# A change to a kernel

A Trainium2 kernel in Tile. Each change is traced through the code before it is run; then its result is given, and at the end why.

## The reference

~~~python
import jax, jax.numpy as jnp
from jax import lax
import numpy as np
D_MODEL = 1024
BATCH = 1
SEQ = 2048
DEPTH = 1
CHUNK = 64
N_LEFT_CHUNKS = 8
A_HEADS = 8
A_HEAD_DIM = 64
A_WIDTH = A_HEADS * A_HEAD_DIM
REL_CLIP = 128
R_HEADS = 8
R_KEY_DIM = 64
R_VAL_DIM = 128
R_QK_WIDTH = R_HEADS * R_KEY_DIM
R_V_WIDTH = R_HEADS * R_VAL_DIM
ROPE_BASE = 10000.0
NORM_EPS = 1e-6
GN_EPS = 1e-5
NEG_INF = -1e30
IN_SPLITS = (A_WIDTH, A_WIDTH, A_WIDTH, A_WIDTH, R_QK_WIDTH, R_QK_WIDTH, R_V_WIDTH, R_V_WIDTH, D_MODEL, D_MODEL)
IN_WIDTH = 4 * A_WIDTH + 2 * R_QK_WIDTH + 2 * R_V_WIDTH + 2 * D_MODEL
kernel_name = "hybrid_chunk_attn_retention_gated"
def rms_norm(x, gain):
    xf = x.astype(jnp.float32)
    y = xf * lax.rsqrt(jnp.mean(xf * xf, axis=-1, keepdims=True) + NORM_EPS)
    return (y * gain.astype(jnp.float32)).astype(x.dtype)
def split_columns(proj):
    outs = []
    start = 0
    for width in IN_SPLITS:
        outs.append(proj[..., start:start + width])
        start += width
    return outs
def rotary(x, positions):
    half = x.shape[-1] // 2
    inv_freq = jnp.power(ROPE_BASE, -jnp.arange(half, dtype=jnp.float32) / half)
    ang = positions.astype(jnp.float32)[:, None] * inv_freq[None, :]
    cos = jnp.cos(ang)[None, :, None, :]
    sin = jnp.sin(ang)[None, :, None, :]
    x1 = x[..., :half].astype(jnp.float32)
    x2 = x[..., half:].astype(jnp.float32)
    out = jnp.concatenate([x1 * cos - x2 * sin, x1 * sin + x2 * cos], axis=-1)
    return out.astype(x.dtype)
def chunk_band_attention(q, k, v, rel_bias):
    B, S, H, d = q.shape
    n_chunks = S // CHUNK
    band = (N_LEFT_CHUNKS + 1) * CHUNK
    q_local = jnp.arange(CHUNK)
    p = jnp.arange(band)
    dist = q_local[:, None] + N_LEFT_CHUNKS * CHUNK - p[None, :]
    idx = jnp.clip(dist, -REL_CLIP, REL_CLIP) + REL_CLIP
    bias = rel_bias[:, idx].astype(jnp.float32)
    valid = (jnp.arange(n_chunks)[:, None] - N_LEFT_CHUNKS + p[None, :] // CHUNK) >= 0
    scale = d ** -0.5
    def one_sequence(args):
        qb, kb, vb = args
        qc = qb.reshape(n_chunks, CHUNK, H, d)
        pad = jnp.zeros((N_LEFT_CHUNKS, CHUNK, H, d), kb.dtype)
        kp = jnp.concatenate([pad, kb.reshape(n_chunks, CHUNK, H, d)], axis=0)
        vp = jnp.concatenate([pad, vb.reshape(n_chunks, CHUNK, H, d)], axis=0)
        k_band = jnp.concatenate([kp[i:i + n_chunks] for i in range(N_LEFT_CHUNKS + 1)], axis=1)
        v_band = jnp.concatenate([vp[i:i + n_chunks] for i in range(N_LEFT_CHUNKS + 1)], axis=1)
        s = jnp.einsum('nqhd,nkhd->nhqk', qc, k_band).astype(jnp.float32) * scale + bias[None]
        s = jnp.where(valid[:, None, None, :], s, NEG_INF)
        w = jax.nn.softmax(s, axis=-1).astype(vb.dtype)
        o = jnp.einsum('nhqk,nkhd->nqhd', w, v_band)
        return o.reshape(S, H, d)
    return lax.map(one_sequence, (q, k, v))
def retention_chunkwise(q, k, v, gn_gain):
    B, S, H, dk = q.shape
    dv = v.shape[-1]
    n_chunks = S // CHUNK
    log_gamma = jnp.log1p(-jnp.exp2(-5.0 - jnp.arange(H, dtype=jnp.float32)))
    j = jnp.arange(CHUNK, dtype=jnp.float32)
    intra_decay = jnp.exp(jnp.abs(j[:, None] - j[None, :])[None] * log_gamma[:, None, None])
    cross_decay = jnp.exp((j + 1.0)[None, :] * log_gamma[:, None])
    state_decay = jnp.exp((CHUNK - 1.0 - j)[None, :] * log_gamma[:, None])
    chunk_decay = jnp.exp(CHUNK * log_gamma)
    qc = q.reshape(B, n_chunks, CHUNK, H, dk) * (dk ** -0.5)
    kc = k.reshape(B, n_chunks, CHUNK, H, dk)
    vc = v.reshape(B, n_chunks, CHUNK, H, dv)
    s = jnp.einsum('bnqhd,bnkhd->bnhqk', qc, kc) * intra_decay
    o_intra = jnp.einsum('bnhqk,bnkhe->bnqhe', s, vc)
    kv = jnp.einsum('bnkhd,hk,bnkhe->nbhde', kc, state_decay, vc).astype(jnp.float32)
    def step(state, kv_n):
        return state * chunk_decay[None, :, None, None] + kv_n, state
    _, state_prev = lax.scan(step, jnp.zeros((B, H, dk, dv), jnp.float32), kv)
    o_cross = jnp.einsum('bnqhd,nbhde->bnqhe', qc, state_prev) * cross_decay.T[:, :, None]
    o = (o_intra + o_cross).astype(jnp.float32).reshape(B, S, H, dv)
    mean = jnp.mean(o, axis=-1, keepdims=True)
    var = jnp.mean(jnp.square(o - mean), axis=-1, keepdims=True)
    o = (o - mean) * lax.rsqrt(var + GN_EPS)
    o = o.reshape(B, S, H * dv) * gn_gain.astype(jnp.float32)
    return o.astype(v.dtype)
def setup_inputs(seed: int = 0) -> dict:
    key = jax.random.key(seed)
    ks = jax.random.split(key, 10)
    x = jax.random.normal(ks[0], (BATCH, SEQ, D_MODEL), jnp.float32)
    norm_gain = 1.0 + 0.01 * jax.random.normal(ks[1], (DEPTH, D_MODEL), jnp.float32)
    w_in = jax.random.normal(ks[2], (DEPTH, D_MODEL, IN_WIDTH), jnp.float32) * D_MODEL ** -0.5
    rel_bias = 0.5 * jax.random.normal(ks[3], (DEPTH, A_HEADS, 2 * REL_CLIP + 1), jnp.float32)
    gn_gain = 1.0 + 0.01 * jax.random.normal(ks[4], (DEPTH, R_V_WIDTH), jnp.float32)
    w_out_attn = jax.random.normal(ks[5], (DEPTH, A_WIDTH, D_MODEL), jnp.float32) * A_WIDTH ** -0.5
    w_out_ret = jax.random.normal(ks[6], (DEPTH, R_V_WIDTH, D_MODEL), jnp.float32) * R_V_WIDTH ** -0.5
    w_out = jax.random.normal(ks[7], (DEPTH, D_MODEL, D_MODEL), jnp.float32) * D_MODEL ** -0.5
    final_gain = 1.0 + 0.01 * jax.random.normal(ks[8], (D_MODEL,), jnp.float32)
    return {"x": x, "norm_gain": norm_gain, "w_in": w_in, "rel_bias": rel_bias,
            "gn_gain": gn_gain, "w_out_attn": w_out_attn, "w_out_ret": w_out_ret,
            "w_out": w_out, "final_gain": final_gain}
def reference(x, norm_gain, w_in, rel_bias, gn_gain, w_out_attn, w_out_ret, w_out, final_gain):
    B, S, _ = x.shape
    positions = jnp.arange(S)
    for l in range(DEPTH):
        h = rms_norm(x, norm_gain[l])
        proj = jnp.einsum('bsd,df->bsf', h, w_in[l])
        q_a, k_a, v_a, g_a, q_r, k_r, v_r, g_r, m_a, m_r = split_columns(proj)
        o_a = chunk_band_attention(q_a.reshape(B, S, A_HEADS, A_HEAD_DIM),
                                   k_a.reshape(B, S, A_HEADS, A_HEAD_DIM),
                                   v_a.reshape(B, S, A_HEADS, A_HEAD_DIM),
                                   rel_bias[l]).reshape(B, S, A_WIDTH)
        branch_a = jnp.einsum('bsf,fd->bsd', o_a * jax.nn.silu(g_a), w_out_attn[l])
        qr = rotary(q_r.reshape(B, S, R_HEADS, R_KEY_DIM), positions)
        kr = rotary(k_r.reshape(B, S, R_HEADS, R_KEY_DIM), positions)
        o_r = retention_chunkwise(qr, kr, v_r.reshape(B, S, R_HEADS, R_VAL_DIM), gn_gain[l])
        branch_r = jnp.einsum('bsf,fd->bsd', o_r * jax.nn.silu(g_r), w_out_ret[l])
        mixed = jax.nn.sigmoid(m_a) * branch_a + jax.nn.sigmoid(m_r) * branch_r
        x = x + jnp.einsum('bsd,de->bse', mixed, w_out[l]).astype(x.dtype)
    return rms_norm(x, final_gain)
_drawn_inputs = setup_inputs
def setup_inputs(seed=0):
    import zlib
    import numpy as np
    out = dict(_drawn_inputs(seed))
    spreads = {}
    factors = {'norm_gain': 7.951, 'rel_bias': 5.108, 'gn_gain': 8.0, 'final_gain': 5.996}
    for name, (base, spread) in spreads.items():
        noise = np.random.default_rng([zlib.crc32(name.encode()), seed]).standard_normal(out[name].shape)
        drawn = base * np.exp(spread * noise) if base else spread * noise
        out[name] = __import__('jax').numpy.asarray(drawn.astype(out[name].dtype))
    for name, factor in factors.items():
        out[name] = (out[name] * factor).astype(out[name].dtype)
    return out
~~~

## The kernel

This version passes the check below. Parts that the changes do not touch are left out, as marked.

~~~python
from collections import deque
from contextlib import ExitStack
import numpy as np
import concourse.bass as bass
import concourse.tile as tile
from concourse import mybir
from concourse._compat import with_exitstack
from concourse.masks import make_identity
F32 = mybir.dt.float32
F32R = mybir.dt.float32r
BF16 = mybir.dt.bfloat16
I32 = mybir.dt.int32
# ... lines 13 to 17 left out
P = 128
SEQ = 2048
DM = 1024
CHUNK = 64
HEADS = 8
HD = 64
DV = 128
B = 512
NB = SEQ // B
T = 256
WIN = 640
ROPE_BASE = 10000.0
NORM_EPS = 1e-6
GN_EPS = 1e-5
MASK = 1e30
RSQRT_MAGIC = 1597463007.0
C_QA, C_KA, C_VA, C_GA = 0, 512, 1024, 1536
C_QR, C_KR, C_VR, C_GR = 2048, 2560, 3072, 4096
C_MA, C_MR = 5120, 6144
# ... lines 37 to 43 stand in the diff
SUMS = 3
LO_LAG = 4
CS = 6
E_PROJ = 23
E_ATT = 16
E_RET = 22
E_MRG = 23
PR_BUFS = 4
ATT_FILLS = (1.0, 1.0)
PV_LAG = 3
RET_FILLS = (1.9, 2.2)
ROT_LATE = 10
# ... lines 56 to 63 stand in the diff
    ctx: ExitStack,
    tc: tile.TileContext,
    x: bass.AP,
    norm_gain: bass.AP,
    w_in: bass.AP,
    rel_rev: bass.AP,
    gn_gain: bass.AP,
# ... lines 71 to 80 left out
):
    nc = tc.nc
    gammas = [1.0 - 2.0 ** (-5.0 - h) for h in range(HEADS)]
    const = ctx.enter_context(tc.tile_pool(name="const", bufs=1))
    res = ctx.enter_context(tc.tile_pool(name="res", bufs=1))
    wp = ctx.enter_context(tc.tile_pool(name="wp", bufs=1))
# ... lines 87 to 91 left out
    def r32(ap):
        return ap.bitcast(F32)
    def ACC(name):
        return ps_acc.tile([P, 512], F32, tag="acc", name=name)
    def C(name, dt=F32):
        return wp.tile([P, 512], dt, tag="c", bufs=CS, name=name)
    def E(name, dt=F32, shape=(P, 512)):
        return epool[0].tile(list(shape), dt, tag="e", name=name)
    def TR(name):
        return xpool[0].tile([P, 512], F32, tag="tr", name=name)
    def D(name, shape, dt=F32):
        return dram.tile(list(shape), dt, name=name)
# ... lines 104 to 120 left out
    strict = [True]
    class Sometimes(Ordered):
        def __getattr__(self, name):
            return super().__getattr__(name) if strict[0] else getattr(self.engine, name)
    pe, act, dve, pool = Ordered(nc.tensor), Sometimes(nc.scalar), Sometimes(nc.vector), Sometimes(nc.gpsimd)
    dma = Ordered(nc.sync).dma_start
    ident = const.tile([P, P], F32, name="ident")
    make_identity(nc, ident)
    gn = const.tile([P, HEADS], F32, name="gn")
# ... lines 130 to 133 left out
    R = [
        [res.tile([P, 4, B], F32R, tag=f"r{m}{n}", name=f"r{m}{n}") for n in range(2)]
        for m in range(7)
    ]
    cscr = [D(f"cs_{m}", [4, P, B]) for m in range(7)]
    qascr = [[D(f"qas_{p}_{b}", [P, 2, 2, T], F32R) for b in range(NB)] for p in range(4)]
    kascr = [[D(f"kas_{h}_{b}", [P, B], F32R) for b in range(NB)] for h in range(HEADS)]
    vascr = [[D(f"vas_{h}_{b}", [P, B], F32R) for b in range(NB)] for h in range(HEADS)]
    krscr = [[D(f"krs_{c}_{b}", [2, 2, 4, 32, 2, T], F32R) for b in range(NB)] for c in range(2)]
    qrscr = [[D(f"qrs_{c}_{b}", [2, 4, 32, 2, 2, T], F32R) for b in range(NB)] for c in range(2)]
    kdscr = [[D(f"kds_{p}_{b}", [P, 2, 2, T], F32R) for b in range(NB)] for p in range(4)]
    vrscr = [[D(f"vrs_{h}_{b}", [P, 4, 2, DV], F32R) for b in range(NB)] for h in range(HEADS)]
    uascr = [[D(f"uas_{p}_{b}", [P, B]) for b in range(NB)] for p in range(4)]
# ... lines 147 to 153 stand in the diff
    mxscr = [D(f"mxs_{b}", [8, P, B]) for b in range(NB)]
    escr = D("escr", [HEADS, 768])
    stscr = [D(f"sts_{p}", [HD, 2 * DV]) for p in range(4)]
    rsscr = [D(f"rss_{s}", [32, B]) for s in range(2)]
    skscr = [D(f"sks_{p}", [P, 2 * DV], F32R) for p in range(4)]
    def rsqrt(v, y, tmp, hv):
        dve.tensor_scalar(tmp.bitcast(I32), v.bitcast(I32), 1, None, ALU.logical_shift_right)
        dve.tensor_scalar(
            y.bitcast(I32), tmp.bitcast(I32), -1.0, RSQRT_MAGIC, ALU.mult, ALU.add
        )
        dve.tensor_scalar(hv, v, -0.5, None, ALU.mult)
        if v.shape[-1] == 1:
            for _ in range(3):
                dve.scalar_tensor_tensor(tmp, y, hv, y, ALU.mult, ALU.mult)
                dve.scalar_tensor_tensor(y, tmp, 1.5, y, ALU.add, ALU.mult)
            return
        for _ in range(3):
            dve.tensor_tensor(tmp, y, hv, ALU.mult)
            dve.tensor_tensor(tmp, tmp, y, ALU.mult)
            dve.scalar_tensor_tensor(y, tmp, 1.5, y, ALU.add, ALU.mult)
    def split(dst_h, dst_l, src, eng=None):
        act.copy(dst_h, src)
        (eng or dve).tensor_tensor(dst_l, src, r32(dst_h), ALU.subtract)
    PRODUCTS = [(0, "b11", "x"), (4, "t2", "y"), (5, "t3", "v"), (1, "b21", "x"),
                (3, "t1", "z"), (2, "t4", "w"), (6, "b22", "z")]
    def to_parts(m, k, t, eng=None):
        split(R[m][0][:, k, :], R[m][1][:, k, :], t, eng)
    steps = [0]
# ... lines 182 to 188 left out
    def later(n, fn):
        order[0] += 1
        deferred.append((steps[0] + n, order[0], fn, free[0]))
        deferred.sort(key=lambda e: e[:2])
    def emit(at=0):
        _, _, fn, was = deferred.pop(at)
# ... lines 195 to 197 left out
    def put(lag, dst, src):
        later(lag, lambda: dma(dst, src))
# ... lines 200 to 204 left out
    class Chunk:
# ... lines 206 to 209 left out
        def load(self, js=None):
            self.raw = self.raw or []
            for j in range(self.job.kh) if js is None else js:
                raw = wp.tile([P, 4, T], F32, tag="raw", bufs=RAWS, name=f"raw_{self.job.name}_{self.c}_{j}")
                (dma if self.job.resident else act.dma_start)(raw, self.job.stream(self.c, j))
                self.raw.append(raw)
        def half(self, j, c):
            if self.job.paired[self.c]:
                return self.raw[j].rearrange("p k (i h c) -> p k h i c", i=4, h=2)[:, :, c]
            return self.raw[j][:, :, c * P:(c + 1) * P]
        def shaped(self, t):
            return t.rearrange("p k (i c) -> p k i c", i=4) if self.job.paired[self.c] else t
        def make(self, key, src, eng):
            name = f"{self.job.name}_{self.c}_{key}"
            ws = [wp.tile([P, 4, P], F32R, tag="p", bufs=PARTS, name=f"w{i}_{name}") for i in "hl"]
            wh, wl = (self.shaped(w) for w in ws)
            act.copy(wh, src)
            soon(LO_LAG if strict[0] else 0, lambda: eng.tensor_tensor(wl, src, r32(wh), ALU.subtract))
            self.parts[key] = ws
        def matmuls(self, o, ws, rs, start, stop):
            for k in range(4):
                mm = lambda a, b, first, last: pe.matmul(
                    o, a[:, k, :], b[:, k, :], start=first, stop=last, skip_group_check=True
                )
                mm(ws[0], rs[0], start and k == 0, False)
                mm(ws[0], rs[1], False, False)
                mm(ws[1], rs[0], False, stop and k == 3)
                if k < 3:
# ... lines 238 to 244 stand in the diff
    SUM_AT = {
        "p": {0: ("t1", "t2"), 4: ("t3",), 3: ("t4",)},
        "g": {0: ("t1", "t2"), 2: ("t3",), 6: ("t4",)},
# ... lines 248 to 254 stand in the diff
        "loose": {0: ("t1", "t2", "t3"), 3: ("t4",)},
    }
    class Strassen(Chunk):
        def sum(self, dst, one, two, ring=None):
            b = self.b
            if dst in b:
                return
            name = f"{dst}_{self.job.name}_{self.c}"
            t = wp.tile([P, 4, P], F32, tag="t", bufs=SUMS, name=name) if ring is None else \
                ring(name).rearrange("p (k c) -> p k c", k=4)
            b[dst] = self.shaped(t)
            pool.tensor_tensor(b[dst], b[one], b[two], ALU.subtract)
        def before(self):
# ... lines 268 to 275 stand in the diff
            for s in SUMS_OF:
                if s[0] in SUM_AT[self.job.orders[self.c] if strict[0] else "loose"].get(n, ()):
                    early = (self.c >= self.job.front or self.c == 0 and s[0] != "t4") and (
                        self.job.orders[self.c] != "h" or s[0] != "t3")
                    self.sum(*s, None if early else E)
        def prepare(self, n):
            self.sums(n)
            for s in SUMS_OF:
                if s[0] == PRODUCTS[n][1]:
                    self.sum(*s)
            late = pool if n in self.job.lo_pool else dve
            self.make(n, self.b[PRODUCTS[n][1]], late)
        def product(self, n):
            job = self.job
            m, _, bank = PRODUCTS[n]
            o = self.bank(bank)
            first = bank not in self.started
            self.started.add(bank)
            yield from self.matmuls(o, self.parts.pop(n), R[m], first, True)
            name = f"{job.name}_{self.c}"
            ps, done = self.ps, self.done
            done.add(n)
            if n == 0:
                self.u2 = C(f"u2_{name}")
                act.copy(self.u2, ps["x"])
            elif n == 1:
                dve.tensor_tensor(self.u2, ps["y"], self.u2, ALU.add)
# ... lines 303 to 317 left out
    class Plain(Chunk):
        def at(self, n):
# ... lines 320 to 333 left out
        def before(self, n):
            c, i, _ = self.at(n)
            self.got[c, i] = self.job.before(self.c, i, c)
    class Front(Chunk):
        def prepare(self, n):
# ... lines 339 to 342 left out
            ws = [R[m][part][:, slot, :].rearrange("p (k c) -> p k c", k=4) for part in range(2)]
            src = self.b[f"b{j + 1}{c + 1}"]
            act.copy(ws[0], src)
            dve.tensor_tensor(ws[1], src, r32(ws[0]), ALU.subtract)
            self.parts[j, c] = ws
        def product(self, n):
            i, j, c = n
            o = self.bank((i, c))
            yield from self.matmuls(o, self.parts[j, c], R[((0, 1), (6, 2))[i][j]], j == 0, j == 1)
            if j:
                self.job.epilogue(self.c, i, c, o, True)
    class Job:
        def __init__(self, name, n, stream, epilogue, lo_pool=(), kh=2, resident=None, before=None, front=0):
            self.name, self.kh, self.stream, self.epilogue = name, kh, stream, epilogue
            self.resident, self.lo_pool, self.before, self.front = resident, lo_pool, before, front
            self.paired = [False] * n
            self.when = 0 if not resident else 2 * (kh - 1)
            self.lead = 1 if not resident else kh
            kind = lambda c: Plain if resident else Front if name == "p0" and c < front else Strassen
# ... lines 362 to 381 stand in the diff
    ready = [0]
    seq = []
    def prime(n):
        while ready[0] < min(n, len(seq)):
            _, ch, k = seq[ready[0]]
            ch.prepare(k)
            ready[0] += 1
            if ahead[0] and strict[0] and ready[0] + 1 < len(seq):
                _, ch, k = seq[ready[0] + 1]
                if isinstance(ch, Strassen):
                    ch.sums(k)
    def dense(jobs):
        chunks = [ch for job in jobs for ch in job.chunks]
        following = dict(zip(chunks, chunks[1:]))
        starts = [k for k, (job, ch, n) in enumerate(seq) if isinstance(ch, Plain) and ch.at(n)[2] == 0]
        count, begins = {}, {}
        for at, (job, ch, n) in enumerate(seq):
# ... lines 399 to 416 stand in the diff
            count[ch] = count.get(ch, 0) + 1
            if at in sooner:
                ch2, js = sooner[at]
                if ch2.raw is None or js[0]:
                    len(ch2.raw or ()) == js[0] and ch2.load(js)
            if count[ch] == job.when + 1 and ch in following and following[ch].raw is None:
                following[ch].load()
            prime(at + ahead[0] + 1)
            while starts and starts[0] <= at + job.lead:
                _, ch2, n2 = seq[starts.pop(0)]
                ch2.before(n2)
            if at in operands:
                operands[at].before()
            for _ in ch.product(n):
                yield True
                free[0] = job.name[0] == "g"
            for fn in hooks.get((job.name, ch.c, n), ()):
                fn()
            yield True
    def step():
        steps[0] += 1
        while deferred and deferred[0][0] <= steps[0]:
            emit()
        going = next(stream[0], None) is not None
# ... lines 441 to 460 left out
    def start_up():
        nc.scalar.dma_start(ng, norm_gain.rearrange("o (k p) -> p (o k)", p=P))
        act.mul(ng, ng, DM ** 0.5)
        ch = jobs[0].chunks[:2]
        xa, xb = ([[E(f"x{i}_{t}_{f}") for f in range(2)] for t in range(4)] for i in "ab")
        junks = [C(f"junk_{k}") for k in range(2)]
        raws = [wp.tile([P, 4, T], F32, tag="raw", bufs=RAWS, name=f"raw_f{n}") for n in range(3)]
# ... lines 468 to 470 left out
        ch[0].b = {"b11": raws[0][:, :, left], "b12": raws[0][:, :, right],
                   "b21": raws[1][:, :, left], "b22": raws[1][:, :, right]}
        ch[1].b = {"b11": raws[2][:, :, left], "b12": raws[2][:, :, right]}
# ... lines 474 to 498 left out
        def turn(ps, k, xs, f, ts=range(4)):
# ... lines 500 to 520 left out
        ps = [TR(f"pa0_{k}") for k in range(4)]
# ... lines 522 to 543 left out
        a11 = [E(f"a11_{k}") for k in range(4)]
# ... lines 545 to 548 left out
        ps = [TR(f"pa1_{k}") for k in range(4)]
# ... lines 550 to 558 left out
        a12 = [E(f"a12_{k}") for k in range(4)]
# ... lines 560 to 567 left out
        ps = [TR(f"p21_{k}") for k in range(4)]
# ... lines 569 to 577 left out
        s3 = [E(f"s3_{k}") for k in range(4)]
# ... lines 579 to 582 left out
        ps = [TR(f"p22_{k}") for k in range(4)]
# ... lines 584 to 589 left out
        s2, s1, s4 = a11, a21, a12
# ... lines 591 to 611 left out
    def second_half(at):
# ... lines 613 to 630 left out
        def piece(k):
            tiles = {}
            def fetch(i, f):
                a = tiles[i, f] = E(f"xs_{k}_{i}_{f}", shape=(P, 4, P))
                rows = x[0, (2 + i) * B:(3 + i) * B, 512 * f + k * P:512 * f + (k + 1) * P]
                dma(a, rows.rearrange("(t p) c -> p t c", p=P))
                later(8, lambda: scale(i, f))
# ... lines 638 to 649 left out
            def store(m, t, lag):
                put(lag + 4, cscr[m][k], t)
            def first():
                s1 = tiles["s1"] = E(f"s1_{k}")
                pool.tensor_tensor(s1, tiles[1, 0], tiles[1, 1], ALU.add)
                store(2, tiles[1, 1], 2)
                store(3, s1, 4)
            def second():
                a11 = tiles[0, 0]
                s2 = tiles["s2"] = E(f"s2_{k}")
                dve.tensor_tensor(s2, tiles["s1"], a11, ALU.subtract)
                dve.tensor_tensor(tiles[1, 0], tiles[1, 0], a11, ALU.subtract)
                store(0, a11, 2)
                store(4, s2, 4)
                store(5, tiles[1, 0], 4)
            def third():
                a12 = tiles[0, 1]
                s4 = E(f"s4_{k}")
                pool.tensor_tensor(s4, a12, tiles["s2"], ALU.subtract)
                store(1, a12, 2)
                store(6, s4, 4)
            fetch(1, 0)
            later(3, lambda: fetch(1, 1))
            later(6, lambda: fetch(0, 0))
            later(10, lambda: fetch(0, 1))
            later(24, first)
            later(28, second)
            later(32, third)
        for k in range(4):
            later(at + 14 * 8 + 18 + 44 * k, lambda k=k: piece(k))
    def refill(m, k, src, lag, low=None):
        wh, wl = R[m][0][:, k, :], R[m][1][:, k, :]
# ... lines 682 to 692 stand in the diff
    def w_stream(w, cols, n=2):
        def stream(c, j):
            return w_cols(w, cols[c], n, j)
        return stream
    def turned(src, name):
        tr = TR(name)
        for t in range(4):
            pe.transpose(tr[:, t * P:(t + 1) * P], src[:, t * P:(t + 1) * P], ident)
# ... lines 701 to 703 left out
    def two(name, shape=(P, 512)):
        return [E(f"{n}_{name}", F32R, shape) for n in "hl"]
    def ep_qa(cc, b, j, src, ps):
        p = 2 * cc + j
        def go():
            qh, ql = two(f"qa_{b}_{p}")
            act.mul(qh, src, -0.125)
            def rest():
                dve.scalar_tensor_tensor(ql, src, -0.125, r32(qh), ALU.mult, ALU.subtract)
                put(PUT, r32(qascr[p][b][:, :, 0, :]), halves(qh))
                put(PUT, r32(qascr[p][b][:, :, 1, :]), halves(ql))
            soon(2, rest)
        go() if ps else soon(1, go)
    def ep_ka(cc, b, j, src, ps):
# ... lines 718 to 734 left out
    def ep_va(cc, b, j, src, ps):
        p = 2 * cc + j
        v = plain(src, ps, f"vat_{b}_{p}")
        def rest():
# ... lines 739 to 743 left out
            def low(i):
                dve.tensor_tensor(vt[i][:, :, HD:P], pv[:, i], r32(vt[i][:, :, 0:HD]), ALU.subtract)
                put(PUT, r32(vascr[2 * p + i][b]), r32(vt[i]).rearrange("p t c -> p (t c)"))
# ... lines 747 to 751 left out
    def load_tables(kind, cc, b):
        two_ = (rot_k[cc], kdecay[cc]) if kind == "k" else (rot_q[0, cc], rot_q[1, cc])
        tables[kind, cc, b] = [E(f"cs_{kind}_{cc}_{b}_{n}") for n in range(2)]
        for t, src in zip(tables[kind, cc, b], two_):
            dma(t, src[:, b * B:(b + 1) * B])
    firsts = {}
    def ep_rotated(kind):
        def epilogue(cc, b, j, src, ps):
            a = plain(src, ps, f"x{kind}_{cc}_{b}_{j}")
            if (kind, cc, b) not in firsts:
                firsts[kind, cc, b] = j, a
                return
            j0, a0 = firsts.pop((kind, cc, b))
            xs = [a, a0] if j0 else [a0, a]
            c, s = tables.pop((kind, cc, b))
            nm = f"{kind}_{cc}_{b}"
            ts = [E(f"t{n}_{nm}") for n in range(2)]
            def cross(n):
                dve.tensor_tensor(ts[n], xs[1 - n], s, ALU.mult)
            def own(n):
                dve.tensor_tensor(xs[n], xs[n], c, ALU.mult)
            def both(n):
                dve.tensor_tensor(xs[n], xs[n], ts[n], ALU.add if n else ALU.subtract)
            late = 0 if b % 2 else ROT_LATE
            for n in range(2):
                later(late + 1 + n, lambda n=n: cross(n))
                later(late + 3 + 2 * n, lambda n=n: own(n))
                later(late + 4 + 2 * n, lambda n=n: both(n))
            (keys if kind == "k" else queries)(cc, b, xs, nm, late)
        return epilogue
    def parted(xs, nm, at, eng, dst):
# ... lines 783 to 786 left out
        def low(n):
            eng.tensor_tensor(ws[n][1], xs[n], r32(ws[n][0]), ALU.subtract)
            for i in range(2):
                put(PUT, dst(i, n), halves(ws[n][i]))
# ... lines 791 to 795 left out
    def keys(cc, b, xs, nm, late):
        parted(xs, nm, late + 9, pool, lambda i, h: r32(krscr[cc][b][:, i, :, :, h]).rearrange("u i c t -> (i c) u t"))
        def turn(u):
# ... lines 799 to 808 left out
            def low(n):
                dve.tensor_tensor(
                    kt[n][:, :, :, HD:P], pk[:, 2 * n:2 * n + 2], r32(kt[n][:, :, :, 0:HD]), ALU.subtract
                )
                put(PUT, r32(kdscr[2 * cc + n][b][:, u]), r32(kt[n]).rearrange("p i t c -> p i (t c)"))
# ... lines 814 to 818 left out
    def ep_vr(cc, b, j, src, ps):
# ... lines 820 to 822 left out
        def rest():
# ... lines 824 to 836 left out
            def low():
                pool.tensor_tensor(vv[1], vc, r32(vv[0]), ALU.subtract)
                for n in range(2):
                    put(PUT, r32(vrscr[h][b][:, :, n, :]), r32(vv[n]))
# ... lines 841 to 844 left out
    def ep_gate(dst, silu):
        def epilogue(cc, b, j, src, ps):
            nm = f"g_{steps[0]}_{b}_{cc}_{j}"
            g = C(nm) if ps or silu else src
            def squashed():
                act.activation(g, src, AF.Tanh, scale=0.5)
                if silu:
                    soon(1, lambda: dve.scalar_tensor_tensor(g, g, 1.0, src, ALU.add, ALU.mult))
            if ps:
                squashed()
            else:
                soon(1, squashed)
            put(8, dst[2 * cc + j][b], g)
        return epilogue
    def projection(name, s, kinds, lo_pool=(), front=0):
        cols = [col + T * cc for col, _, cc in kinds]
        def epilogue(c, i, j, src, ps):
            kinds[c][1](kinds[c][2], 2 * s + i, j, src, ps)
        for c, (col, _, cc) in enumerate(kinds):
            if col in (C_KR, C_QR):
                kind = "k" if col == C_KR else "q"
                for n, i in ((4, 1), (5, 0)) if (name, c) != ("p0", front) else ((5, 1), (2, 0)):
                    hooks[name, c, n] = [lambda a=(kind, cc, 2 * s + i): load_tables(*a)]
        job = Job(name, len(kinds), w_stream(w_in, cols), epilogue, lo_pool, front=front)
        job.cols = cols
        job.paired = [col in (C_KR, C_QR) for col, _, _ in kinds]
# ... lines 871 to 875 left out
    )
    QKV = [QA[0], KA[0], KR[0], VA[0], VR[0], QR[0], KA[1], VR[1], KR[1], QA[1], VR[2], QR[1], VA[1], VR[3]]
    GATES = [(C_GA, ep_gate(uascr, True), cc) for cc in range(2)]
    GATES += [(C_GR, ep_gate(urscr, True), cc) for cc in range(4)]
    GATES += [(C_MA, ep_gate(mascr, False), cc) for cc in range(4)]
    GATES += [(C_MR, ep_gate(mrscr, False), cc) for cc in range(4)]
# ... lines 882 to 906 stand in the diff
            g = C(f"ga_{d}_{b}")
            dma(g, mascr[d][b])
            return g
        return load
    def ep_ba(s):
        def epilogue(c, i, j, ps, g):
            dve.scalar_tensor_tensor(g, g, 1.0, ps, ALU.add, ALU.mult)
            put(4, tascr[2 * c + j][2 * s + i], g)
        return epilogue
# ... lines 916 to 963 stand in the diff
    rows_out, tiny = {}, []
    def before_out(c, i, j):
        t = 2 * c + j
        xr, fg = E(f"xr_{t}_{i}"), E(f"fg_{t}_{i}")
        dma(xr, x[0, t * P:(t + 1) * P, 512 * i:512 * i + 512])
        dma(
            fg, final_gain[512 * i:512 * i + 512].rearrange("(o d) -> o d", o=1).broadcast_to([P, 512]),
        )
        return xr, fg
    def ep_out(c, i, j, src, ps):
        t = 2 * c + j
        xr, fg = jobs[-1].chunks[c].got.pop((i, j))
        if c not in rows_out:
            rows_out[c] = ({}, small.tile([P, 2, 2], F32, tag="fs", bufs=3, name=f"fs_{c}"))
        tiles, fs = rows_out[c]
        def added():
            dve.scalar_tensor_tensor(xr, src, 0.25, xr, ALU.mult, ALU.add)
            later(1, squares)
        def squares():
# ... lines 983 to 985 left out
            tiles[j, i] = fg
            if len(tiles) == 4:
                finish()
        def finish():
# ... lines 990 to 993 left out
            def first():
                dve.scalar_tensor_tensor(v, fs[:, :, 0], NORM_EPS, fs[:, :, 1], ALU.add, ALU.add)
                dve.tensor_scalar(tmp.bitcast(I32), v.bitcast(I32), 1, None, ALU.logical_shift_right)
                dve.tensor_scalar(y.bitcast(I32), tmp.bitcast(I32), -1.0, RSQRT_MAGIC, ALU.mult, ALU.add)
# ... lines 998 to 1181 left out
    def retention(s, ps_ret):
# ... lines 1183 to 1187 left out
        tiles, values, dms = {}, {}, {}
# ... lines 1189 to 1231 left out
        def scores(p, st, i):
# ... lines 1233 to 1240 left out
            got = []
# ... lines 1242 to 1249 left out
            def low(sm):
                got.append(E(f"sl_{nm}", F32R))
                pool.tensor_tensor(got[1], sm, r32(got[0]), ALU.subtract)
            later(1, masked)
            return got
        def update(p, st):
# ... lines 1256 to 1283 left out
            def low(sstk):
                dve.tensor_tensor(sstk[64:128], state, r32(sstk[0:64]), ALU.subtract)
                if st == 3:
                    put(3, r32(skscr[p]), r32(sstk).rearrange("p i c -> p (i c)"))
# ... lines 1288 to 1306 left out
        def evacuate(p, st, ops):
            b, un = st // 2, st % 2
            nm = f"{p}_{st}"
            got = []
# ... lines 1311 to 1325 left out
            def low(o2):
                got.append(E(f"o2l_{nm}", F32R))
                pool.tensor_tensor(got[1], o2, r32(got[0]), ALU.subtract)
# ... lines 1329 to 1380 left out
        chain = [
            lambda: dve.tensor_scalar(var, ssq, 1.0 / DV, GN_EPS, ALU.mult, ALU.add),
            lambda: dve.tensor_scalar(tmp.bitcast(I32), var.bitcast(I32), 1, None, ALU.logical_shift_right),
            lambda: dve.tensor_scalar(y.bitcast(I32), tmp.bitcast(I32), -1.0, RSQRT_MAGIC, ALU.mult, ALU.add),
        ]
        for _ in range(3):
            chain += [
                lambda: dve.scalar_tensor_tensor(tmp, y, -0.5, var, ALU.mult, ALU.mult),
                lambda: dve.tensor_tensor(tmp, tmp, y, ALU.mult),
                lambda: dve.scalar_tensor_tensor(y, tmp, 1.5, y, ALU.add, ALU.mult),
            ]
        chain.append(lambda: dma(rsscr[s], y))
        for n, fn in enumerate(chain):
            later(1 + n, fn)
        fill(len(chain))
    st = open_phase("proj0", E_PROJ, 4)
    jobs = [
        projection("p0", 0, QKV, front=2),
        projection("g0", 0, GATES, (2, 5)),
# ... lines 1400 to 1414 stand in the diff
        end[j.name] = at
# ... lines 1416 to 1438 stand in the diff
        oh = E("oh", shape=(P, NOH))
        ext = E("ext", shape=(HEADS, 257))
        held = E("held", shape=(HEADS, 511))
        dma(oh, onehot[:, 0:NOH])
        dma(ext, rel_rev)
        dma(gn, gn_gain.rearrange("o (k p) -> p (o k)", p=P))
        dma(flip, onehot[:, NOH + 32:NOH + 32 + P])
        def rest():
            dve.tensor_copy(ohr, oh)
            dve.tensor_scalar(ext, ext, -1.0, None, ALU.mult)
            dve.tensor_copy(held, ext[:, 0:1].broadcast_to([HEADS, 511]))
            put(3, escr[:, 511:768], ext)
            put(3, escr[:, 0:511], held)
# ... lines 1452 to 1466 left out
    run_to(end["p0"] + TR_LATER + 4)
    flush()
    st.close()
    limit[0] = end["g0"] - 2
    st = heads(0)
    limit[0] = 1 << 30
# ... lines 1473 to 1503 stand in the diff
def _constants():
    half = HD // 2
    inv = np.power(np.float32(ROPE_BASE), -np.arange(half, dtype=np.float32) / np.float32(half))
    ang = (np.arange(SEQ, dtype=np.float32)[:, None] * inv.astype(np.float32)[None, :]).astype(np.float64)
    cos, sin = np.cos(ang).T, np.sin(ang).T
    lg = np.log1p(-np.exp2(-5.0 - np.arange(HEADS, dtype=np.float64)))
# ... lines 1510 to 1518 left out
    dm = dm.reshape(HEADS, 2, P, T).transpose(0, 2, 1, 3).reshape(HEADS, P, 2 * T)
# ... lines 1520 to 1535 left out
def kernel(**inputs):
# ... lines 1537 to 1543 left out
    for name in _INS:
        a = np.ascontiguousarray(given[name])
        arrays[f"in_{name}_dram"] = a
        args.append(
            nc.dram_tensor(f"in_{name}_dram", a.shape, mybir.dt.from_np(a.dtype), kind="ExternalInput").ap()
        )
    args.append(nc.dram_tensor("out_0_dram", (1, SEQ, DM), F32, kind="ExternalOutput").ap())
# ... lines 1551 to 1554 left out
~~~

## The check

Each version is built for the chip and then run in the instruction-level simulator with its race detector on. The run must end, and the outputs must be finite and agree with the reference within bounds. A version can fail by a data race, a semaphore race, a deadlock, NaN or inf, wrong values, a read of memory that it has not written, or a refusal by the build. The simulator fills memory that was never written with NaN and refuses most reads of bytes that still belong to an earlier tile. Tile gives a tile its slot at its first write; tiles of one tag take their slots in the order in which the code first writes them, while other ready work may be reordered; a deadlock over slots is found when the kernel is built.

## Change 1, to the kernel above

~~~diff
--- before.py
+++ after.py
@@ -37,7 +37,8 @@
 ORDERS = {"p": (0, 4, 1, 2, 3, 5, 6), "g": (0, 1, 3, 2, 4, 5, 6)}
 ORDERS["h"] = (0, 5, 1, 2, 4, 3, 6)
 ORDERS["f"] = LAST = (0, 3, 1, 2, 4, 5, 6)
-ORDERS["s"], ORDERS["o"], ORDERS["l"] = (0, 4, 3, 1, 2, 5, 6), (0, 4, 1, 2, 3, 5, 6), (0, 4, 1, 2, 5, 6, 3)
+ORDERS["b"] = ORDERS["g"]
+ORDERS["o"], ORDERS["l"] = (0, 4, 1, 2, 3, 5, 6), (0, 4, 1, 2, 5, 6, 3)
 AHEAD = 3
 PARTS = 8
 RAWS = 3
@@ -56,8 +57,10 @@
 PUT = 6
 RAW_LEADS = (9, 8)
 TR_LATER = 16
-YR_0 = (2, 10, 1)
-YR_1 = (102, 15, 2)
+YR_0 = (12, 90)
+YR_1 = (6, 42)
+WO = (170, 14)
+PAIRED = ("p1", "br1", "out")
 ONE = 31
 @with_exitstack
 def hybrid_kernel(
@@ -147,7 +150,8 @@
     oascr = [[D(f"oas_{p}_{b}", [P, B]) for b in range(NB)] for p in range(4)]
     urscr = [[D(f"urs_{h}_{b}", [P, B]) for b in range(NB)] for h in range(HEADS)]
     orscr = [[D(f"ors_{p}_{b}", [2, P, B]) for b in range(NB)] for p in range(4)]
-    yrscr = [D(f"yrs_{h}", [P, B]) for h in range(HEADS)]
+    yscr = [[D(f"ys_{s}_{m}", [4, P, B]) for m in range(7)] for s in range(2)]
+    wscr = [D(f"ws_{m}", [4, P, B]) for m in range(7)]
     mascr = [[D(f"mas_{d}_{b}", [P, B]) for b in range(NB)] for d in range(8)]
     mrscr = [[D(f"mrs_{d}_{b}", [P, B]) for b in range(NB)] for d in range(8)]
     tascr = [[D(f"tas_{d}_{b}", [P, B]) for b in range(NB)] for d in range(8)]
@@ -238,7 +242,7 @@
                     yield True
         def bank(self, name):
             if name not in self.ps:
-                two_pools = self.job.name == "out" and name in ("z", "w")
+                two_pools = self.job.name in ("br0", "br1", "out") and name in ("z", "w")
                 self.ps[name] = (TR if two_pools else ACC)(f"ps_{self.job.name}_{self.c}_{name}")
             return self.ps[name]
     SUMS_OF = (("t1", "b12", "b11"), ("t2", "b22", "t1"), ("t3", "b12", "b22"), ("t4", "b21", "t2"))
@@ -248,7 +252,7 @@
         "f": {0: ("t1", "t2"), 2: ("t3",), 6: ("t4",)},
         "first": {0: ("t1",), 3: ("t2",), 2: ("t3",), 5: ("t4",)},
         "second": {1: ("t1", "t2"), 2: ("t3",), 5: ("t4",)},
-        "s": {0: ("t1",), 3: ("t2",), 1: ("t3",), 2: ("t4",)},
+        "b": {0: ("t1", "t2"), 2: ("t3",), 6: ("t4",)},
         "o": {0: ("t1", "t2"), 4: ("t3",), 3: ("t4",)},
         "l": {0: ("t1", "t2"), 4: ("t3",), 2: ("t4",)},
         "h": {0: ("t1", "t2", "t3"), 5: ("t4",)},
@@ -268,8 +272,9 @@
             def load(q):
                 self.got[q] = self.job.before(self.c, *q)
             last = self.job.orders[self.c] == "l"
+            lags = (1, 14, 22, 30) if self.c < self.job.front else (1, 4, 7, 10)
             for k, q in enumerate(((1, 1), (1, 0), (0, 1), (0, 0)) if last else ((0, 0), (1, 1), (1, 0), (0, 1))):
-                later(1 + 3 * k, lambda q=q: load(q))
+                later(lags[k], lambda q=q: load(q))
         def sums(self, n):
             if self.b is None and len(self.raw or ()) == 2:
                 self.b = {f"b{j + 1}{c + 1}": self.half(j, c) for j in range(2) for c in range(2)}
@@ -362,20 +367,20 @@
             self.chunks = [kind(c)(self, c) for c in range(n)]
             per = range(4 * kh) if resident else ORDERS[name[0]]
             self.orders = [name[0]] * n
-            if name == "g0":
+            if name in ("g0", "br0", "br1"):
                 self.orders[-1] = "f"
             if name == "p0":
                 self.orders[front] = "h"
-            if name == "p1":
+            if name in PAIRED:
                 self.orders[:2] = "first", "second"
             if name == "out":
-                self.orders[0], self.orders[-1] = "s", "l"
+                self.orders[-1] = "l"
             seq = [(c, k) for c in range(front, n) for k in (per if resident else ORDERS[self.orders[c]])]
             if front:
-                seq[:0] = [(c, n) for n in LAST for c in range(front)] if name == "p1" else [
+                seq[:0] = [(c, n) for n in LAST for c in range(front)] if name in PAIRED else [
                     (c, (i, j, h)) for i in range(2) for j in range(2) for c in range(front) for h in range(2)
                 ]
-                if name == "p1":
+                if name in PAIRED:
                     seq[1], seq[2] = seq[2], seq[1]
             self.seq = [(self.chunks[c], n) for c, n in seq]
             self.size = 4 * len(self.seq)
@@ -399,18 +404,15 @@
             if isinstance(ch, Strassen):
                 begins.setdefault(ch, at)
         sooner = {at - lead: (ch, [j]) for ch, at in begins.items() for j, lead in enumerate(RAW_LEADS)}
-        one, two_, three = jobs[2].chunks[:3]
-        for ch in (one, two_, three):
-            for lead in RAW_LEADS:
-                sooner.pop(begins[ch] - lead)
-        two_.raw, three.raw = [], []
-        at = begins[one]
-        sooner[at - 9], sooner[at - 6] = (one, [0]), (one, [1])
-        first_out = jobs[-1].chunks[0]
-        at = begins[first_out]
-        for lead in RAW_LEADS:
-            sooner.pop(at - lead)
-        sooner[at - 8], sooner[at - 5] = (first_out, [0]), (first_out, [1])
+        for job in jobs:
+            if job.name in PAIRED:
+                one, two_, three = job.chunks[:3]
+                for ch in (one, two_, three):
+                    for lead in RAW_LEADS:
+                        sooner.pop(begins[ch] - lead)
+                two_.raw, three.raw = [], []
+                at = begins[one]
+                sooner[at - 9], sooner[at - 6] = (one, [0]), (one, [1])
         operands = {begins[ch] - 2: ch for ch in begins if ch.job.before}
         for at, (job, ch, n) in enumerate(seq):
             free[0] = job.name[0] == "g"
@@ -682,11 +684,11 @@
         dma(r32(wl), src)
         later(lag, lambda: act.copy(wh, r32(wl)))
         later(lag + 2, lambda: (low or dve).tensor_tensor(wl, r32(wl), r32(wh), ALU.subtract))
-    def reload(n):
+    def reload(n, src):
         m, at = PRODUCTS[n][0], LAST.index(n)
         for k in range(4):
             t = 4 * at + k
-            later(1, lambda k=k, t=t: refill(m, k, cscr[m][k], 8 + 2 * t - 4 * at, pool if t % 3 == 2 else dve))
+            later(1, lambda k=k, t=t: refill(m, k, src[m][k], 8 + 2 * t - 4 * at, pool if t % 3 == 2 else dve))
     def w_cols(w, col, n, j):
         rows = w.shape[1] // n
         return w[0, rows * j:rows * j + rows, col:col + T].rearrange("(k p) f -> p k f", p=P)
@@ -882,25 +884,53 @@
     def fill_ya(s, i, m):
         for k in range(4):
             later(1 + k, lambda k=k: refill(m, k, oascr[k][2 * s + i], 8))
-    def finish_yr(h, b, m, lead, hold=0):
-        a, u, r = (E(f"{n}_{h}_{b}") for n in ("yr", "yv", "rb"))
-        dma(a, orscr[h // 2][b][h % 2])
-        dma(u, urscr[h][b])
-        dma(r, rsscr[b // 2][8 * b + h].rearrange("(o d) -> o d", o=1).broadcast_to([P, B]))
-        def gated():
-            dve.scalar_tensor_tensor(a, a, gn[:, h:h + 1], u, ALU.mult, ALU.mult)
-        later(lead, gated)
-        later(lead + 2, lambda: pool.tensor_tensor(a, a, r, ALU.mult))
-        if m is None:
-            put(lead + 8, yrscr[h], a)
-            return
-        wh, wl = (w[:, h % 4, :] for w in R[m])
-        at = max(lead + 5, hold - steps[0])
-        later(at, lambda: act.copy(wh, a))
-        later(at + 2, lambda: dve.tensor_tensor(wl, a, r32(wh), ALU.subtract))
-    def fill_yr(j, m):
-        for k in range(4):
-            later(1 + 2 * k, lambda k=k: refill(m, k, yrscr[4 * j + k], 10))
+    def piece_yr(s, k):
+        tiles = {}
+        def fetch(i, j):
+            h, b = 4 * j + k, 2 * s + i
+            a, u, r = (E(f"{n}_{h}_{b}") for n in ("yr", "yv", "rb"))
+            tiles[i, j] = a
+            dma(a, orscr[h // 2][b][h % 2])
+            dma(u, urscr[h][b])
+            dma(r, rsscr[s][8 * b + h].rearrange("(o d) -> o d", o=1).broadcast_to([P, B]))
+            later(14, lambda: dve.scalar_tensor_tensor(a, a, gn[:, h:h + 1], u, ALU.mult, ALU.mult))
+            later(16, lambda: pool.tensor_tensor(a, a, r, ALU.mult))
+        def store(m, t, lag):
+            put(lag + 4, yscr[s][m][k], t)
+        def first():
+            s1 = tiles["s1"] = E(f"ys1_{s}_{k}")
+            pool.tensor_tensor(s1, tiles[1, 0], tiles[1, 1], ALU.add)
+            store(2, tiles[1, 1], 0)
+            store(3, s1, 3)
+        def second():
+            a11 = tiles[0, 0]
+            s2 = tiles["s2"] = E(f"ys2_{s}_{k}")
+            dve.tensor_tensor(s2, tiles["s1"], a11, ALU.subtract)
+            dve.tensor_tensor(tiles[1, 0], tiles[1, 0], a11, ALU.subtract)
+            store(0, a11, 0)
+            store(4, s2, 2)
+            store(5, tiles[1, 0], 2)
+        def third():
+            a12 = tiles[0, 1]
+            s4 = E(f"ys4_{s}_{k}")
+            pool.tensor_tensor(s4, a12, tiles["s2"], ALU.subtract)
+            store(1, a12, 0)
+            store(6, s4, 3)
+        for n, q in enumerate(((1, 0), (1, 1), (0, 0), (0, 1))):
+            later(1 + 3 * n, lambda q=q: fetch(*q))
+        later(23, first)
+        later(27, second)
+        later(30, third)
+    def fill_yr(n):
+        m = PRODUCTS[n][0]
+        for k in range(4):
+            later(1 + 2 * k, lambda k=k: refill(m, k, yscr[0][m][k], 10))
+    def quarters(ch, src):
+        ch.b = {}
+        for key in ("b11", "b12", "b21", "b22"):
+            ch.b[key] = E(f"{key}_{ch.job.name}", shape=(P, 4, P))
+            h = int(key[2]) - 1
+            dma(ch.b[key], src(int(key[1]) - 1)[:, :, h * P:(h + 1) * P])
     def before_ba(s):
         def load(c, i, j):
             d, b = 2 * c + j, 2 * s + i
@@ -916,48 +946,39 @@
     def before_br(s):
         def load(c, i, j):
             d, b = 2 * c + j, 2 * s + i
-            g, ta = C(f"gr_{d}_{b}"), C(f"ta_{d}_{b}")
+            g, ta = E(f"gr_{d}_{b}"), E(f"ta_{d}_{b}")
             dma(g, mrscr[d][b])
             dma(ta, tascr[d][b])
             return g, ta
         return load
     def ep_br(s):
-        def epilogue(c, i, j, ps, got):
-            g, ta = got
-            dve.scalar_tensor_tensor(g, g, 1.0, ps, ALU.add, ALU.mult)
-            pool.tensor_tensor(g, g, ta, ALU.add)
+        def epilogue(c, i, j, src, ps):
+            g, ta = by_name[f"br{s}"].chunks[c].got.pop((i, j))
+            dve.scalar_tensor_tensor(g, g, 1.0, src, ALU.add, ALU.mult)
+            later(1, lambda: pool.tensor_tensor(g, g, ta, ALU.add))
             put(7, mxscr[2 * s + i][2 * c + j], g)
         return epilogue
-    wo = {}
-    def fill_wo(k):
+    def piece_wo(k):
         a = {}
         for i, j in ((0, 0), (1, 0), (1, 1), (0, 1)):
             a[i, j] = E(f"wo_{i}_{j}_{k}")
             row = (4 * j + k) * P
             dma(a[i, j], w_out[0, row:row + P, 512 * i:512 * i + 512])
         s2, s3, s4 = (E(f"ws{n}_{k}") for n in (2, 3, 4))
-        wo[4, k], wo[5, k], wo[2, k], wo[6, k] = s2, s3, a[1, 1], s4
-        def place(m, t, eng):
-            later(1, lambda: act.copy(R[m][0][:, k, :], t))
-            later(3, lambda: eng.tensor_tensor(R[m][1][:, k, :], t, r32(R[m][0][:, k, :]), ALU.subtract))
+        def store(lag, m, t):
+            put(lag, wscr[m][k], t)
         def sums():
             dve.tensor_tensor(s3, a[1, 0], a[0, 0], ALU.subtract)
-            place(0, a[0, 0], pool)
             dve.tensor_tensor(s2, s3, a[1, 1], ALU.add)
+            pool.tensor_tensor(a[1, 0], a[1, 0], a[1, 1], ALU.add)
+            for n, (m, t) in enumerate(((0, a[0, 0]), (2, a[1, 1]), (5, s3), (4, s2), (3, a[1, 0]))):
+                store(2 + n, m, t)
         def rest():
             pool.tensor_tensor(s4, a[0, 1], s2, ALU.subtract)
-            place(1, a[0, 1], dve)
-            pool.tensor_tensor(a[1, 0], a[1, 0], a[1, 1], ALU.add)
-            place(3, a[1, 0], dve)
+            store(5, 1, a[0, 1])
+            store(6, 6, s4)
         later(10, sums)
         later(13, rest)
-    def place_wo(m, first, every):
-        for k in range(4):
-            def low(k=k):
-                eng = pool if k == 2 else dve
-                eng.tensor_tensor(R[m][1][:, k, :], wo[m, k], r32(R[m][0][:, k, :]), ALU.subtract)
-            later(first + every * k, lambda k=k: act.copy(R[m][0][:, k, :], wo[m, k]))
-            later(first + every * k + 2, low)
     def mx_stream(c, j):
         b, u = c // 2, c % 2
         return mxscr[b][4 * j:4 * j + 4, :, T * u:T * u + T].rearrange("k p t -> p k t")
@@ -1400,15 +1421,15 @@
         projection("p1", 1, QKV, front=2),
         projection("g1", 1, GATES, (2, 5)),
     ]
-    RYA = [{(0, 0): 0, (1, 0): 4}, {(0, 0): 5, (1, 0): 2}]
-    RYR = [{(0, 0): 6, (0, 1): 1, (1, 0): 3, (1, 1): 0}, {(0, 0): 4, (0, 1): 5, (1, 0): 2, (1, 1): 6}]
+    RYA = [{(0, 0): 0, (1, 0): 4}, {(0, 0): 2, (1, 0): 6}]
     for s in range(2):
         jobs.append(Job(f"ba{s}", 4, w_stream(w_out_attn, [T * c for c in range(4)], 1), ep_ba(s),
                         kh=1, resident=RYA[s], before=before_ba(s)))
     for s in range(2):
         jobs.append(Job(f"br{s}", 4, w_stream(w_out_ret, [T * c for c in range(4)]), ep_br(s),
-                        resident=RYR[s], before=before_br(s)))
-    jobs.append(Job("out", 8, mx_stream, ep_out, (2, 5), before=before_out))
+                        before=before_br(s), front=2 * s))
+    jobs.append(Job("out", 8, mx_stream, ep_out, (2, 5), before=before_out, front=2))
+    by_name = {j.name: j for j in jobs}
     end, at = {}, 0
     for j in jobs:
         at += j.size
@@ -1416,23 +1437,24 @@
     def hook(name, c, n, fn):
         hooks.setdefault((name, c, n), []).append(fn)
     for n in range(7):
-        hook("g0", 13, n, lambda n=n: reload(n))
+        hook("g0", 13, n, lambda n=n: reload(n, cscr))
+        hook("br0", 3, n, lambda n=n: reload(n, yscr[1]))
+        hook("br1", 3, n, lambda n=n: reload(n, wscr))
     hook("g1", 13, 0, lambda: fill_ya(0, 0, 0))
     hook("g1", 13, 1, lambda: fill_ya(0, 1, 4))
-    for j in range(2):
-        hook("g1", 13, 6, lambda j=j: later(66 * j, lambda: fill_yr(j, RYR[0][0, j])))
     for i in range(2):
         hook("ba0", 1 + i, 0, lambda i=i: fill_ya(1, i, RYA[1][i, 0]))
-    for k in range(4):
-        hook("br1", *divmod(1 + 6 * k, 8), lambda k=k: fill_wo(k))
-    hook("br1", 3, 2, lambda: strict.__setitem__(0, True))
-    for n, m in ((4, 4), (5, 5), (6, 2), (7, 6)):
-        hook("br1", 3, n, lambda n=n, m=m: place_wo(m, *((1, 1) if n < 6 else (n - 4, 2))))
+    for at, n in ((("ba0", 0, 1), 2), (("ba0", 2, 0), 3), (("ba0", 3, 0), 4), (("ba1", 0, 0), 0),
+                  (("ba1", 1, 0), 1), (("ba1", 3, 2), 5), (("ba1", 3, 3), 6)):
+        hook(*at, lambda n=n: fill_yr(n))
+    br1, out_job = by_name["br1"], by_name["out"]
+    hook("br0", 2, 4, lambda: quarters(br1.chunks[1], lambda j: br1.stream(1, j)))
+    hook("br1", 2, 4, lambda: quarters(out_job.chunks[1], lambda j: out_job.stream(1, j)))
     stream = [dense(jobs)]
     seq.extend((job, ch, n) for job in jobs for ch, n in job.seq)
-    for j in (jobs[0], jobs[2]):
-        for i in range(2):
-            hook(j.name, i, 1 if j is jobs[2] else (0, 1, 1), lambda j=j, i=i: j.chunks[2].load([i]))
+    for j in jobs:
+        for i in range(2 if j.front else 0):
+            hook(j.name, i, 1 if j.name in PAIRED else (0, 1, 1), lambda j=j, i=i: j.chunks[2].load([i]))
     start_up()
     ahead[0] = AHEAD
     def tables_():
@@ -1473,31 +1495,20 @@
     flush()
     st.close()
     st = open_phase("proj1", E_PROJ, 4)
-    ch = jobs[2].chunks[1]
-    ch.b = {}
-    for key in ("b11", "b12", "b21", "b22"):
-        ch.b[key] = E(f"{key}_p1", shape=(P, 4, P))
-        j, h = int(key[1]) - 1, int(key[2]) - 1
-        dma(ch.b[key], w_cols(w_in, jobs[2].cols[1], 2, j)[:, :, h * P:(h + 1) * P])
+    quarters(jobs[2].chunks[1], lambda j: jobs[2].stream(1, j))
     run_to(end["g0"])
-    for h in range(HEADS):
-        later(10 + 44 * h, lambda h=h: finish_yr(h, 0, None, 18))
+    for k in range(4):
+        later(YR_0[0] + YR_0[1] * k, lambda k=k: piece_yr(0, k))
     run_to(end["p1"] + TR_LATER + 4)
     flush()
     st.close()
     st = heads(1)
     flush()
     st.close()
-    strict[0] = False
     st = open_phase("mrg", E_MRG, 4)
-    free_at = end["br0"] - 12
-    for s, (first, every, of) in enumerate((YR_0, YR_1)):
-        for n, (i, h) in enumerate((i, h) for i in range(1 - s, 2) for h in range(HEADS)):
-            hold = free_at + h % 4 if s and i and h > 3 else 0
-            later(
-                first + every * n // of,
-                lambda s=s, i=i, h=h, hold=hold: finish_yr(h, 2 * s + i, RYR[s][i, h // 4], 8, hold),
-            )
+    for k in range(4):
+        later(YR_1[0] + YR_1[1] * k, lambda k=k: piece_yr(1, k))
+        later(WO[0] + WO[1] * k, lambda k=k: piece_wo(k))
     while step():
         pass
     st.close()
~~~

### Trace

1. The diff in order.
- ORDERS: "b" is added as a copy of "g"; "s" is removed.
- Constants: YR_0 and YR_1 become pairs; WO and PAIRED are new.
- DRAM: `yrscr` is replaced by `yscr[s][m]` and `wscr[m]`, each [4, P, B].
- `bank`: "z" and "w" of br0, br1 and out now come from TR.
- SUM_AT: "b" replaces "s". `before`: lags (1, 14, 22, 30) for front chunks.
- Job: br0 ends with order "f"; p1, br1 and out start as interleaved pairs.
- `dense`: the raw-load schedule of p1 is applied to all three pairs.
- `reload` takes a source. `piece_yr`, `fill_yr(n)` and `quarters` are new; `piece_wo` writes DRAM instead of R.
- `before_br` uses the E ring; `ep_br` takes a Strassen epilogue's arguments.
- RYA[1] becomes R[2], R[6]; RYR goes; br jobs are no longer resident.
- Hooks are replaced; `strict[0] = False` goes.

2. Algebra of the seven parts. `piece` for x stores m2 = a11', m3 = s1, m0 = a00, m4 = s2, m5 = a10 - a00, m1 = a01, m6 = a01 - s2. `piece_yr` stores the same seven, with h = 4j+k as contraction half j and b = 2s+i as row block i. `piece_wo`: s3 = a10 - a00 goes to 5; s2 = s3 + a11, which equals a10 + a11 - a00, goes to 4; the Pool sum a10 + a11 goes to 3 after both DVE reads in code; s4 = a01 - s2 goes to 6. All seven indices agree. The operands are F32 SBUF tiles on DVE and Pool, both legal.

3. Does every part of `yscr[0]` exist before it is read? Piece k starts at 12 + 90k after end of g0, so k=3 starts at 282; its last put follows at +30+7 = 319. p1 is 14*7*4 = 392 steps long, and `flush()` follows. The first `fill_yr` comes in ba0. All writes precede it in code. `orscr` and `rsscr[0]` come from heads(0), already closed.

4. Which R slots does ba0/ba1 hold while `fill_yr` writes? ba0 reads R[0], R[4]; ba1 reads R[2], R[6]. With the end of g1 as 0: n=2 fills R[5] at step 8, n=3 fills R[1] at 36, n=4 fills R[3] at 52, n=0 fills R[0] at 68, n=1 fills R[4] at 84, n=5 fills R[2] at 124, n=6 fills R[6] at 128. R[0] and R[4] are past ba0's end at 64. R[6] follows the last ba1 product. R[2] follows product 2 of the last chunk; the half/row mapping is in lines left out, but with four products either natural mapping has row 0 finished by then.

5. Are these late fills written before br0 multiplies? `refill` puts the low part at lag+2 = 12, and k=3 starts at +7: R[2] is complete at 124+19 = 143, R[6] at 147. br0 starts at 128 with order (0,1,3,2,4,5,6): product 5 at 148, product 6 at 152. Both fit, by about five steps. ba1's own fills, at ba0 20 and 36, end by about 50, before 64.

6. `yscr[1]`: the merge phase begins at some S. `piece_yr(1, 3)` starts at S+132 and its last put is at about S+170. The first reload is after br0 chunk 3 product 0, at 128+84+4 = 216, so S under about 46 is enough. The removed schedule bounds S: its hold at `end["br0"] - 12` = 228 applied to items due at S+205, which suggests S up to about 23. That is an inference from removed tuning; the heads schedule itself is not printed. `wscr` ends near S+231, and its reload starts at about 240+84+4 = 328. Closed with room.

7. Reload into pairs: br0 and br1 last chunks use "f", equal to LAST, and the hook of product n rewrites only R[m] of that product. From the last chunk's start, part `at` is ready by 4(at+1)+1+3+(8+4at+6)+2, about 8at+24. The pair reads it at 28+8at, or 32 for at=1 after the swap. This suffices.

8. Raw loads, three slots. br0 chunk 0 gets j0 at ba1 product 7 and j1 at product 8; product 8 then loads ba1 chunk 3. Does that third load wait for a read still to be emitted? ba1 chunk 2's raw must be fully read. `prime(at + 4)` at product 7 has prepared products 8 to 10, both halves. The low subtraction is deferred LO_LAG = 4 steps, and `step()` emits deferred work before resuming product 8, exactly 4 yields later. It closes without slack, if `soon` counts steps as its use implies.
For br1 and out, j0 and j1 come at -9 and -6; chunk 2 has raw [] and is loaded by hooks (0,1) and (1,1), as the loop over `j.front` registers. Popped keys B-9..B-6, B+5, B+6 do not meet chunk 3's B+12, B+13.

9. `quarters` for br1 chunk 1 reads w_out_ret. For out chunk 1 it reads `mxscr[0]`, written by br0's i=0 epilogues. It is hooked at br1(2,4), long after their put lag of 7. out chunks 4 to 7 read br1's results, first at product B+19. The first epilogue of an output pops `got`: (0,0) is loaded at lag 1 from 8 steps before; the lag 14, 22, 30 loads precede outputs that need product 4 at position 8 or later.

10. E ring, 23 slots. In mrg, `piece_yr` peaks at 12 (fetch +10 to +15). piece 3 peaks near 151..170, and br0 then holds about 10 gate tiles (three loads of the next chunk, 6, plus about 4 left): 22. Around 240, `piece_wo` has up to 7, the quarters 4, the sums 2, old gates 4 and new gates 4: 21. In p1, 12 for the piece, about 6 for chunk 1's quarters and sums, 1 for chunk 0's t4 and 2 or so for epilogues: 21. Tight; no overflow appears in these approximate counts.

11. PSUM. br pairs: ACC serves x, y, v and TR serves z, w. Pair order x0 x0 x1 x1 y0 y1 v0 v1 z0 z1 w0 w1 z0 z1 asks for four TR banks, z0 z1 w0 w1, and four are opened in "mrg". The Trainium skill says a `first_mm` clears a bank's written bits; each named bank is its own tile, so the groups do not share one.

12. `ep_br`: DVE writes g in place, Pool adds ta one step later, the put is at 7. `by_name` is assigned before any epilogue runs. A remaining strict order adds edges along code order only, and each producer found above stands earlier in code.

13. Weighing: no wrong index or early read was found. The riskiest new access is the slot demand on tag "e" during `piece_yr(1, 3)`, closed by about 22 of 23; next is the R[6] fill for br0, closed by 147 before 152. A slot deadlock is the leading alternative, since the schedule of heads is not printed. The forecast is that the version passes.

Verdict before the run: it passes the check (chance of passing: 75 in 100).

### Result

The version passed the check.

## Why change 1 passed

A near version produced NaN or inf:

~~~text
NonfiniteError: ws_0_340 has 65536 nan elements, 100%
~~~

From that version to this one:

~~~diff
--- before.py
+++ after.py
@@ -60,5 +60,5 @@
 YR_0 = (12, 90)
 YR_1 = (6, 42)
-WO = (252, 18)
+WO = (170, 14)
 PAIRED = ("p1", "br1", "out")
 ONE = 31
~~~

`piece_wo` now writes its seven parts to DRAM, and `reload(n, wscr)` reads them back during br1's last chunk. This is where the near version broke.

Count from the start of ba0, with the "mrg" phase opened at step S. With `WO = (170, 14)`, piece 3 starts at S+212, `sums` runs at S+222, the put of `wscr[0]` comes at S+224 and the last put at S+231. The sizes are ba0 64, ba1 64 and br0 112, so br1 starts at 240. `hook("br1", 3, 0, ...)` fires at 328, and the reads of `wscr[0]` are issued at 329. About 105 - S steps remain.

The near version's `WO = (252, 18)` puts piece 3 at S+306 and its `wscr[0]` put at S+318. Once S exceeds about 11, the reload is emitted before that write and no dependency on it can arise. The message fits. `ws_0` is the name given to `wscr[0]`, and 65536 is 128 x 512, one [P, B] piece, wholly NaN. The message does not name the piece.

The rule comes from the check's text: memory never written is filled with NaN. The code decides which access is emitted first. S itself follows from lines left out.

On a chip. No chip run of this version is shown, and a pass in the simulator leaves that open.

The trace in hindsight. Step 6 decided it: `wscr` ends near S+231 and the reload starts at about 328.

Step 6 is false in "228". The old br0 had 8 products in each of 4 chunks, 128 steps, so `free_at` was 64 + 64 + 128 - 12 = 244. The inferred "up to about 23" becomes 39, still under the 46 that is enough.

Step 7 is false in "4(at+1)+1+3" and "8at+24". Every k uses `later(1, ...)`, so readiness is 8at+21.

Step 10 is low in "up to 7" for `piece_wo`. Its pieces start 14 steps apart and each runs 19 steps to its last put, so when a piece loads its four tiles about four of the one before are still in use, which makes about 8.

Step 13 ranked the "e" slots and the R[6] fill highest and left out the `wscr` reload. Step 10's ring counts and step 6's S were estimates resting partly on left-out lines. The pass settles the slot doubt and that S was small enough.

To carry over. When resident operands are moved through a DRAM scratch with deferred writes and deferred reloads, count the step at which the last piece's put is emitted against the first reload of that part, including the phase's starting offset.
